# A change to a kernel

A Trainium2 kernel in raw Bass. Each change is traced through the code before it is run; then its result is given, and at the end why.

## The inputs

From the reference program:

~~~python
D_MODEL = 1024
BATCH = 1
SEQ = 512
DEPTH = 1
CHUNK = 64
Q_BLOCK = 128
NORM_EPS = 1e-6
MLA_HEADS = 8
MLA_Q_RANK = 384
MLA_KV_RANK = 256
MLA_NOPE = 64
MLA_ROPE = 32
MLA_QK_DIM = MLA_NOPE + MLA_ROPE
MLA_V = 64
ROPE_THETA = 10000.0
FOX_HEADS = 8
FOX_HEAD_DIM = 64
FOX_WIDTH = FOX_HEADS * FOX_HEAD_DIM
SSM_HEADS = 16
SSM_HEAD_DIM = 64
SSM_INNER = SSM_HEADS * SSM_HEAD_DIM
SSM_GROUPS = 2
SSM_STATE = 128
SSM_CONV = 4
SSM_XBC = SSM_INNER + 2 * SSM_GROUPS * SSM_STATE
D_FF = 2816
FFN_CONV = 3
N_BRANCH = 3
MLA_OUT = MLA_HEADS * MLA_V
MLA_IN = MLA_Q_RANK + MLA_KV_RANK + MLA_ROPE
FOX_IN = 3 * FOX_WIDTH + FOX_HEADS
SSM_IN = SSM_INNER + SSM_XBC + SSM_HEADS
GATE_IN = N_BRANCH * D_MODEL
D_IN = MLA_IN + FOX_IN + SSM_IN + GATE_IN
PLE_DIM = 256
BRANCH_WIDTH = D_MODEL // 2
N_BRANCH_2 = 4
SG_BLOCK = 128
SG_GROUPS = 4
SG_WIDTH = BRANCH_WIDTH
GLA_HEADS = 4
GLA_DK = 64
GLA_DV = BRANCH_WIDTH // GLA_HEADS
GLA_RANK = 16
GLA_TAU = 16.0
ATT_HEADS = 8
ATT_BAND = 9
def setup_inputs(seed=0):
    out = dict(first_inputs(seed))
    for name, value in second_inputs(seed + 1).items():
        if name != "x":
            out[name + "_2"] = value
    return out
def setup_inputs(seed=0):
    import zlib
    import numpy as np
    out = dict(_drawn_inputs(seed))
    spreads = {}
    factors = {'norm_mix_g': 3.041,
     'b_gate': 8.0,
     'mla_q_norm_g': 8.0,
     'mla_kv_norm_g': 8.0,
     'mla_q_gain': 8.0,
     'mla_k_gain': 8.0,
     'fox_q_gain': 8.0,
     'fox_k_gain': 8.0,
     'ssm_conv_b': 22.78,
     'ssm_D': 180.979,
     'ssm_norm_g': 20.242,
     'norm_ffn_g': 3.566,
     'ffn_conv_b': 7.219,
     'sg_ln_g_2': 42.073,
     'sg_ln_b_2': 172.765,
     'gla_b_a_2': 5.881,
     'gla_norm_g_2': 37.459,
     'conv_dw_b_2': 19.132,
     'conv_ln_g_2': 145.233,
     'conv_ln_b_2': 200.0,
     'b_gate_2': 29.6,
     'norm3_g_2': 200.0,
     'b_ple_gate_2': 200.0,
     'norm1_g_2': 2.783,
     'sg_b_2': 29.363,
     'gla_w_a2_2': 3.502,
     'att_rel_bias_2': 24.466,
     'norm2_g_2': 8.0,
     'p_2': 8.0,
     'w_ple_gate_2': 8.0,
     'w_ple_2': 8.0}
    for name, (base, spread) in spreads.items():
        noise = np.random.default_rng([zlib.crc32(name.encode()), seed]).standard_normal(out[name].shape)
        drawn = base * np.exp(spread * noise) if base else spread * noise
        out[name] = __import__('jax').numpy.asarray(drawn.astype(out[name].dtype))
    for name, factor in factors.items():
        out[name] = (out[name] * factor).astype(out[name].dtype)
    return out
~~~

## The kernel

This version passes the check below. Parts that the changes do not touch are left out, as marked.

~~~python
from contextlib import ExitStack
import numpy as np
import concourse.bass as bass
from concourse import mybir
F32 = mybir.dt.float32
F32R = mybir.dt.float32r
I32 = mybir.dt.int32
ALU = mybir.AluOpType
ACT = mybir.ActivationFunctionType
AX = mybir.AxisListType.X
P = 128
# ... lines 12 to 19 stand in the diff
    KT = DM // P
    ROPE = 32
    NOPE = 64
    DQ = NOPE + ROPE
    HEADS = 8
    HD = 64
    SH = A["ssm_D"].shape[1]
    QR = A["mla_w_uq"].shape[1]
# ... lines 28 to 34 stand in the diff
    STEPS = 4 * NT
    PAIR_BANK = 7
# ... lines 37 to 42 left out
    first, second = ([(n, *x) for x in branch_order(4)] for n in range(2))
# ... lines 44 to 49 left out
    stages = STAGES if STOP is None else STAGES[:STAGES.index(STOP) + 1]
    with ExitStack() as ctx:
        def sb(name, shape, dt=F32):
            return ctx.enter_context(nc.sbuf_tensor(name, shape, dt))
        def sem(name):
            return ctx.enter_context(nc.semaphore(name))
        with ExitStack() as again:
            spare_r = again.enter_context(nc.sbuf_tensor("spare_r", [P, NT * DM], F32R))
        X = sb("X", [P, NT, DM])
# ... lines 59 to 68 left out
        AREA = 25600
        WH = sb("WH", [P, RING, SLAB], F32R)
        with ExitStack() as again:
            WL = again.enter_context(nc.sbuf_tensor("WL", [P, RING, SLAB], F32R))
        W = sb("W", [P, RING, SLAB])
        with ExitStack() as again:
            arena_r = again.enter_context(nc.sbuf_tensor("arena_r", [P, AREA], F32R))
        with ExitStack() as again:
            again.enter_context(nc.sbuf_tensor("before_slots", [P, 14336], F32))
            slots_r = again.enter_context(nc.sbuf_tensor("slots_r", [P, 8192], F32R))
# ... lines 79 to 102 left out
        ps = [ctx.enter_context(nc.psum_tensor(f"ps{i}", [P, 512], F32)) for i in range(NB)]
        def split_at(off, *shape):
            return at(off, *shape, area=arena_r)
# ... lines 106 to 131 left out
        def plain(ap):
            return ap.bitcast(F32)
        def at(off, *shape, area=None):
            n = int(np.prod(shape))
            v = (arena if area is None else area)[:, off:off + n]
            if len(shape) == 1:
                return v
            names = "abcd"[:len(shape)]
            return v.rearrange(f"p ({' '.join(names)}) -> p {' '.join(names)}",
                               **{c: s for c, s in zip(names, shape)})
        def bc(ap, shape):
            return ap.to_broadcast(shape)
        pe_done = sem("pe_done")
        bank_free = [sem(f"bank_free{b}") for b in range(NB)]
        slab_in = [sem(f"slab_in{b}") for b in range(RING)]
        slab_hi = sem("slab_hi")
        slab_lo = sem("slab_lo")
        slab_piece = sem("slab_piece")
        hi_ready = sem("hi_ready")
# ... lines 151 to 200 left out
        acc_ready = sem("acc_ready")
        act_ready = sem("act_ready")
        y_split = sem("y_split")
        sum_ready = sem("sum_ready")
        prod_ready = sem("prod_ready")
# ... lines 206 to 209 left out
        h_ready = sem("h_ready")
# ... lines 211 to 222 left out
        pool_zero = sem("pool_zero")
# ... lines 224 to 239 left out
        b11_in, b12_in, b21_in, b22_in = sem("b11_in"), sem("b12_in"), sem("b21_in"), sem("b22_in")
        f1_in = [sem(f"f1_in{j}") for j in range(4)]
        t1_made, t2_made, t3_made, t4_made = sem("t1_made"), sem("t2_made"), sem("t3_made"), sem("t4_made")
        part_done = sem("part_done")
        chain_read = sem("chain_read")
        squared = sem("squared")
        s1_made, s2_made, s3_made, s4_made = sem("s1_made"), sem("s2_made"), sem("s3_made"), sem("s4_made")
        form_hi = sem("form_hi")
        a_forms, b_forms, c_forms = sem("a_forms"), sem("b_forms"), sem("c_forms")
# ... lines 249 to 257 left out
        def win(c0, c1, name="w_in"):
            return A[name][0, :, c0:c1].rearrange("(k p) n -> p k n", p=P)
# ... lines 260 to 280 left out
        def band_p():
            q = at(18432, 2560)
            return by_tile(q[:, 0:256], q[:, 256:768], q[:, 768:1536], q[:, 1536:2560])
# ... lines 284 to 315 left out
        def pcol(name, k, n=1):
            return par[:, col[name] + k:col[name] + k + n]
        HOME, DONE = {}, {}
        slabs = []
        release = []
        stage_slabs = []
# ... lines 322 to 328 left out
        BIAS = 14336
        GLU, CONV = 23040, 6144
        first_params = [p for p in place if p[1] < P]
        slab_of = {}
        def use(eng, name):
            eng.wait_ge(pe_done, DONE[name])
            return ps[HOME[name][0]]
        def freed(ins, name):
            ins.then_inc(bank_free[HOME[name][0]], 1)
        def taken(eng, name):
            eng.wait_ge(bank_free[HOME[name][0]], HOME[name][1] + 1)
# ... lines 340 to 344 left out
        CHUNKS, PAIRS, FORMS = 4, 4, 7
        PARTS = [("P1", 0, "A", "b11", 0, 0), ("P5", 3, "C", "t1", 2, 1), ("P2", 1, "B", "b21", 0, 0),
                 ("P6", 4, "A", "t2", 0, 1), ("P3", 6, "C", "b22", 0, 1), ("P7", 5, "A", "t3", 2, 1),
                 ("P4", 2, "A", "t4", 2, 0)]
        PART_BANKS = {"A": 0, "B": 2, "C": 4}
        FORM_HI, FORM_LO, RAW_SLOTS, RELU, SQ = 0, 7168, 14336, 22528, 23552
        XN_OF = {4: (RAW_SLOTS, RAW_SLOTS + 4096)}
        raw_of, f2_slabs = {}, []
# ... lines 353 to 368 left out
        def part_end(c, name, t=1):
            return part_done, 14 * c + 2 * [p[0] for p in PARTS].index(name) + t + 1
# ... lines 371 to 376 stand in the diff
        @block.tensor
        def _(pe):
# ... lines 379 to 393 left out
            def slab(kt, cols, *pieces):
                i = len(slabs)
                slabs.append((kt, cols, pieces))
# ... lines 397 to 402 stand in the diff
            def product(out_, st, mv, first, last, chained=False):
                pe.matmul(out_, st[0], mv[0], start=first, stop=False, skip_group_check=chained)
                pe.matmul(out_, st[0], mv[1], start=False, stop=False, skip_group_check=chained)
                return pe.matmul(out_, st[1], mv[0], start=False, stop=last, skip_group_check=chained)
# ... lines 407 to 484 left out
            def norm(tag, n):
                norm_now[:] = [tag, n, [0, 0]]
                norm_half(0)
# ... lines 488 to 802 left out
            def pe_down(tag, name, k0, kn, need):
                full = A[name][0].rearrange("(k p) n -> p k n", p=P)
                ht = pair(0, kn)
                asked = [0]
                def src(k, t):
                    if asked[0] <= k:
                        pe.wait_ge(h_ready, need - kn + k + 1)
                        asked[0] = k + 1
# ... lines 811 to 825 stand in the diff
                        c = 2576 + 512 * i + 256 * j
                        w = slab(KT, 256, win(c, c + 256, "w_in_2"))
# ... lines 828 to 998 left out
            def pe_ple():
# ... lines 1000 to 1023 left out
                for t in range(NT):
                    b = bank(("pg", t, 1))
                    for k in range(KT):
                        if t == 0 and k == 4:
                            ws.append(slab(4, 512, full[:, 4:8, 512:1024]))
                        mm = product(b[:, :], hnt(k, t), [x[:, k % 4, :] for x in ws[k // 4]], k == 0, k == KT - 1)
                    mm.then_inc(pe_done, 1)
                slab_read()
# ... lines 1032 to 1040 stand in the diff
            for s in stages:
                program[s]()
# ... lines 1043 to 1045 left out
        def _(sp):
# ... lines 1047 to 1072 left out
            def chunk_weights(c):
# ... lines 1074 to 1088 left out
                sp.wait_ge(*part_end(c - 1, "P3"))
                second_weights(c, "b11", b11_in)
                sp.wait_ge(*part_end(c - 1, "P7"))
                second_weights(c, "b12", b12_in)
                sp.wait_ge(*part_end(c - 1, "P4"))
# ... lines 1094 to 1100 stand in the diff
                        chunk_weights(c)
# ... lines 1102 to 1105 left out
                if i == 1:
                    xr = A["x"][0].rearrange("(t p) d -> p t d", p=P)
                    for t in range(2, NT):
                        sp.dma_start(X[:, t, :], xr[:, t, :]).then_inc(x_in[t], 16)
                    for ap, start, n in first_params[1:]:
                        sp.dma_start(rows[start % P:start % P + n, start // P, 0:ap.shape[1]], ap)\
# ... lines 1112 to 1118 stand in the diff
                for ap in pieces:
                    n = ap.shape[-1]
                    sp.dma_start(dst[:, :, c:c + n], ap).then_inc(slab_in[i % RING], 16)
# ... lines 1122 to 1135 left out
        def _(pool):
            chain = [0]
            def link(ins):
                chain[0] += 1
                ins.then_inc(pool_chain, 1)
                pool.wait_ge(pool_chain, chain[0])
# ... lines 1142 to 1203 left out
            def attention(first, steps, p):
                for step in range(steps):
                    pool.wait_ge(sums_inverted, first + step + 1)
                    s = 2 * (step % STEPS) + 1
# ... lines 1208 to 1214 stand in the diff
            def pool_norm1():
                pool.wait_ge(rel_tab, 1)
                pool.dma_start(rel_dram, at(512, 640)[0:HEADS, :]).then_inc(rel_out, 16)
                pool.wait_ge(rel_out, 16)
            def pool_convin():
# ... lines 1220 to 1223 left out
                bias = at(BIAS, HEADS, 512)
                for h in range(HEADS):
# ... lines 1226 to 1232 stand in the diff
                boundary(pool, gpsimd_end, k)
        @block.scalar
        def _(act):
# ... lines 1236 to 1238 left out
            def split(upto):
                while made[0] < min(upto + 1, len(slabs)):
# ... lines 1241 to 1247 stand in the diff
                        if what < 4:
                            act.wait_ge(f1_in[what], 16 * c)
                        else:
                            arrived(c, PARTS[what - 4][3])
                    else:
# ... lines 1253 to 1258 stand in the diff
                else:
                    act.wait_ge({"t1": t1_made, "t2": t2_made, "t3": t3_made, "t4": t4_made}[source], c + 1)
# ... lines 1261 to 1271 left out
            def result(name):
                split(slab_of[name] + 1)
                return use(act, name)
            def link(ins):
                chain[0] += 1
                ins.then_inc(act_chain, 1)
                act.wait_ge(act_chain, chain[0])
# ... lines 1279 to 1293 left out
            def act_norm(n, gain, tag=None):
# ... lines 1295 to 1300 stand in the diff
                    cols = slice(half * S // 2, (half + 1) * S // 2)
# ... lines 1302 to 1305 left out
                if tag is None:
# ... lines 1307 to 1318 left out
                        square(t, n)
# ... lines 1320 to 1326 stand in the diff
                    if t == NT - 1:
# ... lines 1328 to 1336 stand in the diff
                for now in range(steps + LAG):
                    if now < steps:
                        tag, j, pair, t = step_of(tags, now)
# ... lines 1340 to 1465 left out
                def silu(c):
                    act.wait_ge(acc_ready, c + 1)
                    dst = acc[:, c % 3, :] if c < 8 else BC[:, c - 8, :]
                    act.activation(dst, acc[:, c % 3, :], ACT.Silu).then_inc(act_ready, 1)
# ... lines 1470 to 1561 left out
                        rows_high("G2", n)
                    gate_out("G2", n, kind, cc, j)
# ... lines 1564 to 1592 stand in the diff
                    for c in range(4):
                        b = result((name, c))
                        src = backwards(b[:, :]) if name == "aq" else in_tiles(b[:, :])
# ... lines 1596 to 1714 left out
                def high(i, first, n):
                    src = raw[:, 1 + first:1 + first + n, :].rearrange("p a b -> p (a b)")
                    act.activation(form(i, first, n, "hi"), src, ACT.Copy).then_inc(form_hi, 1)
# ... lines 1718 to 1741 left out
            def act_ple():
# ... lines 1743 to 1763 left out
                for t in range(NT):
# ... lines 1765 to 1773 left out
                    act.activation(stat2[:, t:t + 1], stat2[:, t:t + 1], ACT.Sqrt, bias=stat[:, t:t + 1],
                                   scale=1.0 / DM).then_inc(norm_root, 1)
                    if t < NT - 1:
                        act.activation(stat2[:, 24 + t:25 + t], ones[:, 0:1], ACT.Sigmoid)
            program = {
# ... lines 1779 to 1787 stand in the diff
            }
            for k, s in enumerate(stages):
# ... lines 1790 to 1794 left out
        def _(dve):
# ... lines 1796 to 1799 left out
            def split(upto):
                while made[0] < min(upto + 1, len(slabs)):
                    j = made[0]
# ... lines 1803 to 1808 stand in the diff
                        if what >= 4:
                            sums_of(c, PARTS[what - 4][3])
# ... lines 1811 to 1816 stand in the diff
                if source in ("b21", "t2"):
                    dve.wait_ge(t4_made, c + 1)
                if source in ("b22", "t2"):
                    dve.wait_ge(t1_made, c + 1)
# ... lines 1821 to 1837 left out
            def result(name):
                split(slab_of[name] + 1)
                return use(dve, name)
            def copied(name):
                split(slab_of[name] + 1)
                taken(dve, name)
            def high():
                highs[0] += 1
                dve.wait_ge(hi_ready, highs[0])
# ... lines 1847 to 1851 left out
            def link(ins):
                chain[0] += 1
                ins.then_inc(dve_chain, 1)
                dve.wait_ge(dve_chain, chain[0])
# ... lines 1856 to 1905 left out
            def dve_norm(n, gain, tag=None):
# ... lines 1907 to 1922 left out
                if tag is None:
# ... lines 1924 to 1937 left out
                    lows(1)
# ... lines 1939 to 1952 stand in the diff
                    for t in range(NT):
# ... lines 1954 to 1956 left out
                lows(0, 0, KT // 2)
# ... lines 1958 to 1964 stand in the diff
                def least(step):
                    tag, j, pair, t = step_of(tags, step)
# ... lines 1967 to 1994 left out
                    src = backwards(b[:, :]) if tag == "band" else in_tiles(b[:, :])
# ... lines 1996 to 2098 left out
                freed(dve.tensor_scalar(Ka[:, :, :, HD + 1], f, -1.0, None, ALU.mult), "FT")
# ... lines 2100 to 2350 left out
            def add(tag, t, half):
                b = result((tag, t, half))
                sl = slice(half * 512, (half + 1) * 512)
                freed(dve.tensor_tensor(X[:, t, sl], X[:, t, sl], b[:, :], ALU.add), (tag, t, half))
            def dve_add(tag):
# ... lines 2356 to 2389 stand in the diff
                    split(i + 1)
# ... lines 2391 to 2567 left out
                def sum3(c):
                    s = chunk_slots(c)
                    dve.wait_ge(b22_in, 16 * (c + 1))
                    dve.wait_ge(b12_in, 16 * (c + 1))
                    dve.wait_ge(*slab_before(c, "t3"))
                    dve.tensor_tensor(raw_slot(s["t3"])[0], raw_slot(s["b22"])[0], raw_slot(s["b12"])[0], ALU.subtract)\
                        .then_inc(t3_made, 1)
# ... lines 2575 to 2579 left out
                    dve.tensor_tensor(raw_slot(s["t2"])[0], raw_slot(s["t3"])[0], raw_slot(s["b11"])[0], ALU.add)\
# ... lines 2581 to 2584 left out
                    dve.tensor_tensor(raw_slot(s["b12"])[0], raw_slot(s["b22"])[0], raw_slot(s["t2"])[0], ALU.subtract)\
                        .then_inc(t1_made, 1)
                def sum4(c):
                    s = chunk_slots(c)
                    dve.wait_ge(b21_in, 16 * (c + 1))
                    dve.wait_ge(*slab_before(c, "t4"))
                    dve.wait_ge(t2_made, c + 1)
                    dve.tensor_tensor(raw_slot(s["t4"])[0], raw_slot(s["b21"])[0], raw_slot(s["t2"])[0], ALU.subtract)\
                        .then_inc(t4_made, 1)
                def square(i, tile):
                    dve.wait_ge(squared, 2 * i + tile + 1)
                def low(i, first, n, made_ready):
                    highs2[0] += 1
                    dve.wait_ge(form_hi, highs2[0])
                    src = raw[:, 1 + first:1 + first + n, :].rearrange("p a b -> p (a b)")
                    dve.tensor_tensor(form(i, first, n, "lo"), src, plain(form(i, first, n, "hi")), ALU.subtract)\
                        .then_inc(made_ready, 1)
# ... lines 2602 to 2662 left out
            def dve_ple():
# ... lines 2664 to 2695 left out
                for t in range(NT):
# ... lines 2697 to 2705 left out
                    dve.tensor_scalar(X[:, t, :], xf[:, t, :], stat2[:, t:t + 1], None, ALU.mult).then_inc(x_ready, 1)
# ... lines 2707 to 2715 stand in the diff
            for k, s in enumerate(stages):
# ... lines 2717 to 2738 left out
~~~

## The check

Each version is built for the chip and then run in the instruction-level simulator with its race detector on. The run must end, and the outputs must be finite and agree with the reference within bounds. A version can fail by a data race, a semaphore race, a deadlock, NaN or inf, wrong values, a read of memory that it has not written, or a refusal by the build. The simulator fills memory that was never written with NaN and refuses most reads of bytes that still belong to an earlier tile. The race detector takes semaphore waits and drains, with what follows from them, as order. Queue order serves between TensorE's matmuls and transposes, except in the row-tile case below; on another engine it does not order a compute instruction's write after an earlier compute instruction's read, whatever the distance. It also counts as data races, when nothing orders them, two engines on one PSUM bank and 32-partition quadrant, reads included; two matmuls from different row tiles of one tiling mode into one bank and quadrant; and two Pool instructions in which different Q7 cores both read or both write the same 16 partitions, the cores being counted from each operand's start partition. A wait on an engine's compute instruction covers its earlier compute instructions. Most reads of SBUF or PSUM bytes last written under another tensor's name are refused, padding included.

## Change 1, to the kernel above

~~~diff
--- before.py
+++ after.py
@@ -12,8 +12,24 @@
 EPS = 1e-6
 NEG = -1e30
 STOP = None
-STAGES = ["init", "mla", "ssm", "gates1", "wout1", "ffn1a", "down1a", "ffn1b", "down1b",
+STAGES = ["init", "mla", "ssm", "gates1", "wout1", "ffn1",
           "convin", "band", "sgu", "gla", "gates2", "wout2", "ffn2", "ple"]
+class Seven:
+    def __init__(self, tag, pairs, sem, hi, lo):
+        self.tag, self.pairs, self.hi, self.lo, self.first = tag, pairs, hi, lo, []
+        self.b11_in, self.b12_in = sem(tag + "_b11_in"), sem(tag + "_b12_in")
+        self.b21_in, self.b22_in = sem(tag + "_b21_in"), sem(tag + "_b22_in")
+        self.t1_made, self.t2_made = sem(tag + "_t1_made"), sem(tag + "_t2_made")
+        self.t3_made, self.t4_made = sem(tag + "_t3_made"), sem(tag + "_t4_made")
+        self.part_done, self.chain_read = sem(tag + "_part_done"), sem(tag + "_chain_read")
+        self.s1_made, self.s2_made = sem(tag + "_s1_made"), sem(tag + "_s2_made")
+        self.s3_made, self.s4_made = sem(tag + "_s3_made"), sem(tag + "_s4_made")
+        self.form_hi = sem(tag + "_form_hi")
+        self.a_forms, self.b_forms, self.c_forms = sem(tag + "_a_forms"), sem(tag + "_b_forms"), sem(tag + "_c_forms")
+    def before(self, c):
+        return sum(self.pairs[:c])
+    def chunk(self, i):
+        return max(c for c in range(len(self.pairs)) if self.before(c) <= i)
 def build(nc, A, out):
     S, DM = A["x"].shape[1:]
     NT = S // P
@@ -28,7 +44,6 @@
     KVR = A["mla_w_ukv"].shape[1]
     DFF = A["ffn_w_down"].shape[1]
     FT = DFF // P
-    FA = FT // 2 + 1
     RING = 3
     SLAB = 256 * KT
     NB = 8
@@ -371,6 +386,26 @@
         def form(i, first, n, area):
             off = (FORM_HI if area == "hi" else FORM_LO) + (i % PAIRS) * FORMS * 256 + first * 256
             return at(off, 256 * n, area=arena_r)
+        def part_end_of(g, c, name, t=1):
+            return g.part_done, 14 * c + 2 * [p[0] for p in PARTS].index(name) + t + 1
+        def form_of(g, i, first, n, area):
+            off = (g.hi if area == "hi" else g.lo) + (i - g.before(g.chunk(i))) * FORMS * 256 + first * 256
+            return at(off, 256 * n, area=arena_r)
+        F1 = Seven("dn1", [2, 3, 3, 3], sem, 0, 5376)
+        tap_made = sem("tap_made")
+        F1_BLOCKS = {"b21": 14336, "t4": 14336, "b11": 15872, "b12": 17408, "t1": 17408, "b22": 18944}
+        F1_T3, F1_PAIR, F1_CONV, F1_ACC = 12800, 10752, 20480, 22544
+        F1_N = 1536
+        part_of = {}
+        def part_raw(c, source):
+            if source == "t2":
+                return W[:, (F1.first[c] - 3) % RING, 0:F1_N]
+            return at(F1_T3 if source == "t3" else F1_BLOCKS[source], F1_N)
+        def part_low(c, source):
+            if source in ("b21", "t2", "t3"):
+                return WL[:, (F1.first[c] - {"b21": 1, "t2": 2, "t3": 3}[source]) % RING, 0:F1_N]
+            off = F1_BLOCKS[source] - RAW_SLOTS
+            return slots_r[:, off:off + F1_N]
         NORMS = {0: 0, 1: 1, 2: 2, 3: 3, 4: 4, "final": 5}
         SSQ = {0: 0, "ssm": 4, 1: 8, 2: 12, 3: 16, 4: 20, "final": 24}
         block = ctx.enter_context(nc.Block())
@@ -397,6 +432,8 @@
                 release.append(None)
                 pe.wait_ge(slab_lo, i + 1)
                 low = WL[:, i % RING, :] if i not in raw_of else raw_slot(raw_of[i])[1]
+                if i in part_of:
+                    low = part_low(part_of[i][0], PARTS[part_of[i][1]][3])
                 return [w[:, 0:kt * cols].rearrange("p (k n) -> p k n", k=kt) for w in (WH[:, i % RING, :], low)]
             def slab_read():
                 release[-1] = (pe_done, len(DONE))
@@ -811,15 +848,56 @@
                     return [h[:, k, t * P:(t + 1) * P] for h in ht]
                 for half in range(2):
                     gemm_t_long(tag, full, 512 * half, src, half, k0, kn)
-            def pe_ffn1(i0, i1):
-                for i in range(i0, i1):
-                    c = i * P
-                    w = slab(KT, 256, win(c, c + P, "ffn_w_up"), win(DFF + c, DFF + c + P, "ffn_w_up"))
-                    if i == 0:
-                        gemm_f_by_halves(("up", i), w, 2)
-                    else:
-                        gemm_f(("up", i), w, KT, 0, 2, hn)
-                    slab_read()
+            def pe_ffn1():
+                done = 0
+                for c in range(len(F1.pairs)):
+                    for i in range(done, min(FT, 2 * F1.before(c + 1) + 1)):
+                        w = slab(KT, 256, win(i * P, i * P + P, "ffn_w_up"), win(DFF + i * P, DFF + i * P + P, "ffn_w_up"))
+                        if i == 0:
+                            gemm_f_by_halves(("up", i), w, 2)
+                            ring[:] = [6, 7, 2, 3]
+                        else:
+                            gemm_f(("up", i), w, KT, 0, 2, hn)
+                        slab_read()
+                        done = i + 1
+                    down_parts(c)
+                ring[:] = list(range(NB))
+            def down_parts(c):
+                F1.first.append(len(slabs))
+                pairs, last = F1.pairs[c], c == len(F1.pairs) - 1
+                asked = {}
+                def part_slab(m):
+                    part_of[len(slabs)] = (c, m)
+                    return slab(pairs, 512)
+                def products(m, w, ks):
+                    name, f, group, source, t0, cols = PARTS[m]
+                    forms = F1.a_forms if f == 0 else F1.b_forms if f <= 3 else F1.c_forms
+                    for t in range(2):
+                        if ks[0] == 0 and name in ("P1", "P5", "P2"):
+                            bank((F1.tag, c, group, t), counted=False, pinned=PART_BANKS[group] + t)
+                        elif ks[0] == 0:
+                            pe.wait_ge(F1.chain_read, 8 * c + {"P6": 0, "P3": 2, "P7": 4, "P4": 6}[name] + t + 1)
+                        b = ps[PART_BANKS[group] + t]
+                        for k in ks:
+                            if t == 0:
+                                pe.wait_ge(forms, F1.before(c) + k + 1)
+                            st = [form_of(F1, F1.before(c) + k, f, 1, h)[:, t * P:(t + 1) * P] for h in ("hi", "lo")]
+                            mm = product(b[:, :], st, [x[:, k, :] for x in w],
+                                         k == 0 and name in ("P1", "P5", "P2"), k == pairs - 1, True)
+                        if ks[-1] == pairs - 1:
+                            mm.then_inc(F1.part_done, 1)
+                    if ks[-1] == pairs - 1:
+                        release[F1.first[c] + m] = part_end_of(F1, c, name)
+                products(0, part_slab(0), range(pairs))
+                m = 1
+                if last:
+                    ws = [part_slab(1), part_slab(2)]
+                    for ks in (range(pairs - 1), range(pairs - 1, pairs)):
+                        for j in range(2):
+                            products(1 + j, ws[j], ks)
+                    m = 3
+                for m in range(m, len(PARTS)):
+                    products(m, part_slab(m), range(pairs))
             def pe_band():
                 for i, name in enumerate(("aq", "ak")):
                     for j in range(2):
@@ -1032,9 +1110,7 @@
             program = {
                 "init": lambda: (pe_init(), norm("n1", 0)), "mla": pe_mla,
                 "ssm": pe_ssm, "gates1": pe_gates1,
-                "wout1": lambda: (pe_wout("wo1", "w_out", 8, 8192), norm("n2", 1)), "ffn1a": lambda: pe_ffn1(0, FA),
-                "down1a": lambda: pe_down("dn1a", "ffn_w_down", 0, FA, FA), "ffn1b": lambda: pe_ffn1(FA, FT),
-                "down1b": lambda: (pe_down("dn1b", "ffn_w_down", FA, FT - FA, FT), norm("n3", 2)),
+                "wout1": lambda: (pe_wout("wo1", "w_out", 8, 8192), norm("n2", 1)), "ffn1": lambda: (pe_ffn1(), norm("n3", 2)),
                 "convin": pe_convin, "band": pe_band, "sgu": pe_sgu, "gla": pe_gla, "gates2": pe_gates2,
                 "wout2": lambda: (pe_wout("wo2", "w_out_2", 16, 0), norm("n4", 3)), "ffn2": lambda: (pe_ffn2(), norm("n5", 4)), "ple": pe_ple,
             }
@@ -1094,7 +1170,25 @@
                 second_weights(c, "b22", b22_in)
                 sp.wait_ge(*release[f2_slabs[11 * c]])
                 first_weights(c, 3)
+            down1 = A["ffn_w_down"][0].rearrange("(k p) n -> p k n", p=P)
+            def down_blocks(c):
+                if c == 0:
+                    sp.wait_ge(pe_done, DONE["n2", 1, KT // 2 - 1])
+                else:
+                    sp.wait_ge(*part_end_of(F1, c - 1, "P4"))
+                pairs = F1.pairs[c]
+                for name, loaded_sem in (("b22", F1.b22_in), ("b12", F1.b12_in), ("b11", F1.b11_in), ("b21", F1.b21_in)):
+                    k0, n0 = 2 * F1.before(c) + int(name[1]) - 1, 512 * (int(name[2]) - 1)
+                    dst = at(F1_BLOCKS[name], pairs * 512).rearrange("p (k n) -> p k n", k=pairs)
+                    sp.dma_start(dst, down1[:, k0:2 * F1.before(c + 1):2, n0:n0 + 512]).then_inc(loaded_sem, 16)
+            ffn1_first = stage_slabs[stages.index("ffn1") - 1] + 1
             for i, (kt, cols, pieces) in enumerate(slabs):
+                if i == ffn1_first + 3:
+                    down_blocks(0)
+                if i - 10 in F1.first[:-1]:
+                    down_blocks(F1.first.index(i - 10) + 1)
+                if i in part_of:
+                    continue
                 if i in f2_slabs[3:]:
                     c, j = divmod(f2_slabs.index(i), 11)
                     if j == 0 or (c, j) == (0, 4):
@@ -1112,7 +1206,9 @@
                             .then_inc(first_params_in, 16)
                 if i == RING:
                     parameters()
-                if i >= RING:
+                if i - 7 in F1.first:
+                    sp.wait_ge(*release[i - 4])
+                elif i >= RING:
                     sp.wait_ge(*release[i - RING])
                 dst = W[:, i % RING, 0:kt * cols].rearrange("p (k n) -> p k n", k=kt)
                 c = 0
@@ -1208,7 +1304,7 @@
                     pool.tensor_scalar(weights(p, s), weights(p, s), rowinv[:, s:s + 1], None, ALU.mult)\
                         .then_inc(odd_weights_ready, 1)
             def pool_ffn1():
-                pool.memset(at(12288, 4, 516)[:, :, 0:2], 0.0).then_inc(pool_zero, 1)
+                pool.memset(at(F1_CONV, 4, 516)[:, :, 0:2], 0.0).then_inc(pool_zero, 1)
             def pool_gla():
                 pool.memset(at(16384, NT, 2, 256), 0.0).then_inc(pool_zero, 1)
                 pool.memset(at(8192, 4, S), 0.0).then_inc(pool_zero, 1)
@@ -1226,7 +1322,7 @@
                     src = bass.AP(rel_dram.tensor, h * 640, [[1, P], [1, 512]])
                     pool.dma_start(bias[:, h, :], src).then_inc(rel_tiles, 16)
                 pool.memset(at(GLU, 4, 542)[:, :, 0:30], 0.0).then_inc(pool_zero, 1)
-            program = {"init": lambda: (pool_init(), pool_norm1()), "mla": pool_heads, "band": lambda: attention(2 * STEPS, STEPS, band_p()), "ssm": pool_ssm, "ffn1a": pool_ffn1, "gla": pool_gla, "convin": pool_convin}
+            program = {"init": lambda: (pool_init(), pool_norm1()), "mla": pool_heads, "band": lambda: attention(2 * STEPS, STEPS, band_p()), "ssm": pool_ssm, "ffn1": pool_ffn1, "gla": pool_gla, "convin": pool_convin}
             for k, s in enumerate(stages):
                 if s in program:
                     program[s]()
@@ -1241,7 +1337,12 @@
                     j = made[0]
                     n = slabs[j][0] * slabs[j][1]
                     src = W[:, j % RING, :]
-                    if j in raw_of:
+                    if j in part_of:
+                        c, m = part_of[j]
+                        act.wait_ge(*release[j - RING])
+                        src = part_raw(c, PARTS[m][3])
+                        block_ready(c, PARTS[m][3])
+                    elif j in raw_of:
                         c, what = divmod(f2_slabs.index(j), 11)
                         act.wait_ge(*release[j - RING])
                         src = raw_slot(raw_of[j])[0]
@@ -1253,6 +1354,11 @@
                         act.wait_ge(slab_in[j % RING], 16 * loaded(j))
                     act.activation(WH[:, j % RING, 0:n], src[:, 0:n], ACT.Copy).then_inc(slab_hi, 1)
                     made[0] += 1
+            def block_ready(c, source):
+                if source[0] == "b":
+                    act.wait_ge({"b11": F1.b11_in, "b21": F1.b21_in, "b22": F1.b22_in}[source], 16 * (c + 1))
+                else:
+                    act.wait_ge({"t1": F1.t1_made, "t2": F1.t2_made, "t3": F1.t3_made, "t4": F1.t4_made}[source], c + 1)
             def arrived(c, source):
                 if source[0] == "b":
                     act.wait_ge({"b11": b11_in, "b21": b21_in, "b22": b22_in}[source], 16 * (c + 1))
@@ -1295,6 +1401,8 @@
                 def added(t):
                     if tag == "ffn2":
                         taken(act, ("dn2", CHUNKS - 1, "C" if t < 2 else "A", t % 2))
+                    elif tag == "ffn1":
+                        taken(act, (F1.tag, len(F1.pairs) - 1, "C" if t < 2 else "A", t % 2))
                     else:
                         taken(act, (tag, t, 1))
                 def evict(half):
@@ -1320,7 +1428,7 @@
                     split(1)
                     evict(1)
                     return
-                if tag != "ffn2":
+                if tag not in ("ffn1", "ffn2"):
                     act_only_splits(tag)
                 act.activation(hb[:, 7:8], ones[:, 0:1], ACT.Sqrt)
                 for t in range(NT):
@@ -1328,9 +1436,9 @@
                         evict(0)
                     added(t)
                     square(t, n)
-                    if tag == "ffn2" and t == 1:
-                        split(stage_slabs[-2] + 1)
-                split(stage_slabs[-2] + 2 if tag == "ffn2" else slab_of[tag, 0, 1] + 2)
+                    if tag in ("ffn1", "ffn2") and t == 1:
+                        split(stage_slabs[stages.index(tag)] + 1)
+                split(stage_slabs[stages.index(tag)] + 2 if tag in ("ffn1", "ffn2") else slab_of[tag, 0, 1] + 2)
                 evict(1)
             def attention(tags, first, p, pts, beside_scores=None):
                 steps = len(tags) * STEPS
@@ -1564,29 +1672,60 @@
             def act_only_splits(tag):
                 for half in range(2):
                     split(slab_of[tag, 0, half] + 1)
-            def act_ffn1(i0, i1):
-                raw, acc, p, hh = at(12288, 2, 2, 516), at(14352, 2, 2, S), at(16400, 2, S), split_at(0, i1 - i0, S)
+            def act_ffn1():
+                raw, acc, q = at(F1_CONV, 2, 2, 516), at(F1_ACC, 2, 2, S), at(F1_PAIR, 8, 256)
                 act.wait_ge(pool_zero, 3)
                 n0 = 12
-                def silu(i):
+                def high(i, first, n):
+                    src = q[:, 1 + first:1 + first + n, :].rearrange("p a b -> p (a b)")
+                    act.activation(form_of(F1, i, first, n, "hi"), src, ACT.Copy).then_inc(F1.form_hi, 1)
+                def tap(i, c):
+                    b = use(act, (("up", i), c))
+                    k = i + c * FT
+                    if i >= 2:
+                        act.wait_ge(acc_ready, n0 + 2 * (i - 2) + c + 1)
+                    freed(act.activation(raw[:, i % 2, c, 2:2 + S], b[:, :], ACT.Copy), (("up", i), c))
+                    if i >= 2:
+                        act.wait_ge(prod_ready, i - 1)
+                    taken(act, (("up", i), c))
+                    act.activation(acc[:, i % 2, c, :], raw[:, i % 2, c, 0:S], ACT.Identity,
+                                   scale=pcol("ffn_w0", k), bias=pcol("ffn_b", k)).then_inc(tap_made, 1)
+                def forms(i):
+                    pair = i // 2
+                    c = F1.chunk(pair)
+                    if i % 2 == 0:
+                        act.wait_ge(prod_ready, i + 1)
+                        if c > 0 and pair == F1.before(c):
+                            act.wait_ge(*part_end_of(F1, c - 1, "P1"))
+                        high(pair, 0, 1)
+                    else:
+                        act.wait_ge(F1.s1_made, pair + 1)
+                        high(pair, 1, 3)
+                        act.wait_ge(F1.s4_made, pair + 1)
+                        high(pair, 4, 3)
+                c = 0
+                for i in range(FT):
+                    n, p = slab_of[("up", i), 1], F1.first[c]
+                    last = c == len(F1.pairs) - 1
+                    split(n + 2 if n < p - 1 else p + 1 if last else p + 2)
+                    tap(i, 0)
+                    tap(i, 1)
                     act.wait_ge(acc_ready, n0 + 2 * i + 1)
                     act.activation(acc[:, i % 2, 0, :], acc[:, i % 2, 0, :], ACT.Silu).then_inc(act_ready, 1)
-                def high(i):
-                    act.wait_ge(prod_ready, i + 1)
-                    act.activation(hh[:, i - i0, :], p[:, i % 2, :], ACT.Copy).then_inc(hi_ready, 1)
-                for i in range(i0, i1 + 2):
-                    if i < i1:
-                        for c in range(2):
-                            b = result((("up", i), c))
-                            if i >= 2:
-                                act.wait_ge(acc_ready, n0 + 2 * (i - 2) + c + 1)
-                            freed(act.activation(raw[:, i % 2, c, 2:2 + S], b[:, :], ACT.Copy), (("up", i), c))
-                            if i == i1 - 1 and c == 0:
-                                split(slab_of[("up", i), c] + 2)
-                    if i0 <= i - 1 < i1:
-                        silu(i - 1)
-                    if i - 2 >= i0:
-                        high(i - 2)
+                    if n < p - 1:
+                        forms(i)
+                    if n == p - 2:
+                        split(p + 1)
+                    if n == p - 1:
+                        if last:
+                            forms(i)
+                            split(p + 3)
+                        else:
+                            split(p + 3)
+                            forms(i)
+                        for m in range(4, 9 if not last else 7):
+                            split(p + m)
+                        c += 1
             def act_band():
                 QT, KT_, V = at(8192, 4, S), at(10240, 4, S), at(12288, NT, 512)
                 for name, dst, sc in (("aq", QT, -HD ** -0.5), ("ak", KT_, 1.0)):
@@ -1779,9 +1918,7 @@
                 "init": lambda: (act_init(), act_norm(0, "mix_g")), "mla": act_mla,
                 "ssm": act_ssm, "gates1": act_gates1,
                 "wout1": lambda: act_norm(1, "ffn_g", "wo1"),
-                "ffn1a": lambda: act_ffn1(0, FA),
-                "down1a": lambda: act_only_splits("dn1a"), "ffn1b": lambda: act_ffn1(FA, FT),
-                "down1b": lambda: act_norm(2, "norm1", "dn1b"), "convin": act_convin, "band": act_band, "sgu": act_sgu,
+                "ffn1": lambda: (act_ffn1(), act_norm(2, "norm1", "ffn1")), "convin": act_convin, "band": act_band, "sgu": act_sgu,
                 "gla": act_gla, "gates2": act_gates2,
                 "wout2": lambda: act_norm(3, "norm2", "wo2"),
                 "ffn2": lambda: (act_ffn2(), act_norm(4, "norm3", "ffn2")), "ple": act_ple,
@@ -1803,6 +1940,10 @@
                     n = slabs[j][0] * slabs[j][1]
                     dve.wait_ge(slab_hi, j + 1)
                     raw, low = W[:, j % RING, :], WL[:, j % RING, :]
+                    if j in part_of:
+                        c, m = part_of[j]
+                        raw, low = part_raw(c, PARTS[m][3]), part_low(c, PARTS[m][3])
+                        block_free(c, PARTS[m][3])
                     if j in raw_of:
                         raw, low = raw_slot(raw_of[j])
                         c, what = divmod(f2_slabs.index(j), 11)
@@ -1811,6 +1952,19 @@
                     dve.tensor_tensor(low[:, 0:n], raw[:, 0:n], plain(WH[:, j % RING, 0:n]),
                                       ALU.subtract).then_inc(slab_lo, 1)
                     made[0] += 1
+            def block_free(c, source):
+                p = F1.first[c]
+                if source == "b11":
+                    dve.wait_ge(F1.t2_made, c + 1)
+                if source == "b21":
+                    dve.wait_ge(*release[p - 1])
+                if source == "b22":
+                    dve.wait_ge(F1.t1_made, c + 1)
+                if source == "t2":
+                    dve.wait_ge(*release[p - 2])
+                    dve.wait_ge(F1.t4_made, c + 1)
+                if source == "t3":
+                    dve.wait_ge(slab_lo, p + 4)
             def sums_of(c, source):
                 if source == "b11":
                     dve.wait_ge(t2_made, c + 1)
@@ -1939,14 +2093,14 @@
                     return
                 if n == 1:
                     dve.wait_ge(x_again, 16)
-                if tag == "ffn2":
-                    add_part = dve_ffn2()
+                if tag in ("ffn1", "ffn2"):
+                    add_part = dve_ffn1() if tag == "ffn1" else dve_ffn2()
                     for m in (5, 6):
                         for t in range(2):
-                            add_part(CHUNKS - 1, m, t)
+                            add_part(len(F1.pairs) - 1 if tag == "ffn1" else CHUNKS - 1, m, t)
                             if m == 5:
                                 made(t)
-                    split(stage_slabs[-2] + 1)
+                    split(stage_slabs[stages.index(tag)] + 1)
                 else:
                     for t in range(NT):
                         add(tag, t, 0)
@@ -1958,7 +2112,7 @@
                 made(NT - 2)
                 lows(0, KT // 2, KT)
                 made(NT - 1)
-                split(stage_slabs[-2] + 2 if tag == "ffn2" else slab_of[tag, 0, 1] + 2)
+                split(stage_slabs[stages.index(tag)] + 2 if tag in ("ffn1", "ffn2") else slab_of[tag, 0, 1] + 2)
                 lows(1)
             def attention(tags, first, p, pts, mask, dst, beside_scores=None):
                 steps = len(tags) * STEPS
@@ -2356,34 +2510,121 @@
                 for half in range(2):
                     for t in range(NT):
                         add(tag, t, half)
-            def dve_ffn1(i0, i1):
-                raw, acc, p = at(12288, 2, 2, 516), at(14352, 2, 2, S), at(16400, 2, S)
-                hh, hl = split_at(0, i1 - i0, S), split_at((i1 - i0) * S, i1 - i0, S)
-                for i in range(i0, i1 + 2):
-                    if i < i1:
-                        for c in range(2):
-                            k = i + c * FT
-                            y, r = acc[:, i % 2, c, :], raw[:, i % 2, c, :]
-                            copied((("up", i), c))
-                            if i >= 2:
-                                dve.wait_ge(prod_ready, i - 1)
-                            link(dve.tensor_scalar(y, r[:, 0:S], pcol("ffn_w0", k), pcol("ffn_b", k), ALU.mult, ALU.add))
-                            link(dve.scalar_tensor_tensor(y, r[:, 1:1 + S], pcol("ffn_w1", k), y, ALU.mult, ALU.add))
-                            dve.scalar_tensor_tensor(y, r[:, 2:2 + S], pcol("ffn_w2", k), y, ALU.mult, ALU.add)\
-                                .then_inc(acc_ready, 1)
-                            if i == i1 - 1 and c == 0:
-                                split(slab_of[("up", i), c] + 2)
-                    if i0 <= i - 1 < i1:
-                        dve.wait_ge(act_ready, 12 + i)
-                        dve.wait_ge(acc_ready, 12 + 2 * i)
-                        if i >= 3:
-                            dve.wait_ge(h_ready, i - 2)
-                        dve.tensor_tensor(p[:, (i - 1) % 2, :], acc[:, (i - 1) % 2, 0, :],
-                                          acc[:, (i - 1) % 2, 1, :], ALU.mult).then_inc(prod_ready, 1)
-                    if i - 2 >= i0:
-                        high()
-                        dve.tensor_tensor(hl[:, i - 2 - i0, :], p[:, i % 2, :], plain(hh[:, i - 2 - i0, :]),
-                                          ALU.subtract).then_inc(h_ready, 1)
+            def dve_ffn1():
+                raw, acc, q = at(F1_CONV, 2, 2, 516), at(F1_ACC, 2, 2, S), at(F1_PAIR, 8, 256)
+                A21, A11, A12, A22, S1, S2, S3, S4 = [q[:, j, :] for j in range(8)]
+                form_highs = [0]
+                def taps(i):
+                    for c in range(2):
+                        k = i + c * FT
+                        y, r = acc[:, i % 2, c, :], raw[:, i % 2, c, :]
+                        dve.wait_ge(tap_made, 2 * i + c + 1)
+                        link(dve.scalar_tensor_tensor(y, r[:, 1:1 + S], pcol("ffn_w1", k), y, ALU.mult, ALU.add))
+                        dve.scalar_tensor_tensor(y, r[:, 2:2 + S], pcol("ffn_w2", k), y, ALU.mult, ALU.add)\
+                            .then_inc(acc_ready, 1)
+                def gated(i):
+                    dve.wait_ge(act_ready, 12 + i + 1)
+                    dve.wait_ge(acc_ready, 12 + 2 * i + 2)
+                    dst = q[:, 0:2, :][:, ::-1, :] if i % 2 == 0 else q[:, 2:4, :]
+                    g = acc[:, i % 2].rearrange("p c (a b) -> p c a b", a=2)
+                    dve.tensor_tensor(dst, g[:, 0], g[:, 1], ALU.mult).then_inc(prod_ready, 1)
+                    dve.wait_ge(prod_ready, i + 1)
+                def low(i, first, n, made_ready):
+                    form_highs[0] += 1
+                    dve.wait_ge(F1.form_hi, form_highs[0])
+                    src = q[:, 1 + first:1 + first + n, :].rearrange("p a b -> p (a b)")
+                    dve.tensor_tensor(form_of(F1, i, first, n, "lo"), src, plain(form_of(F1, i, first, n, "hi")),
+                                      ALU.subtract).then_inc(made_ready, 1)
+                def forms(i):
+                    pair = i // 2
+                    if i % 2 == 0:
+                        if pair > 0:
+                            dve.wait_ge(F1.c_forms, pair)
+                        dve.tensor_tensor(S3, A11, A21, ALU.subtract).then_inc(F1.s3_made, 1)
+                        low(pair, 0, 1, F1.a_forms)
+                        return
+                    dve.tensor_tensor(S1, A21, A22, ALU.add).then_inc(F1.s1_made, 1)
+                    dve.wait_ge(F1.s1_made, pair + 1)
+                    dve.tensor_tensor(S2, S1, A11, ALU.subtract).then_inc(F1.s2_made, 1)
+                    dve.wait_ge(F1.s2_made, pair + 1)
+                    dve.tensor_tensor(S4, A12, S2, ALU.subtract).then_inc(F1.s4_made, 1)
+                    dve.wait_ge(F1.s3_made, pair + 1)
+                    dve.wait_ge(F1.s4_made, pair + 1)
+                    low(pair, 1, 3, F1.b_forms)
+                    low(pair, 4, 3, F1.c_forms)
+                def block(c, source):
+                    return part_raw(c, source)[:, 0:512 * F1.pairs[c]]
+                def sum3(c):
+                    dve.wait_ge(F1.b22_in, 16 * (c + 1))
+                    dve.wait_ge(F1.b12_in, 16 * (c + 1))
+                    dve.tensor_tensor(block(c, "t3"), block(c, "b22"), block(c, "b12"), ALU.subtract)\
+                        .then_inc(F1.t3_made, 1)
+                def sums21(c):
+                    dve.wait_ge(F1.b11_in, 16 * (c + 1))
+                    dve.wait_ge(*release[F1.first[c] - 3])
+                    dve.wait_ge(F1.t3_made, c + 1)
+                    dve.tensor_tensor(block(c, "t2"), block(c, "t3"), block(c, "b11"), ALU.add).then_inc(F1.t2_made, 1)
+                    dve.wait_ge(F1.t2_made, c + 1)
+                    dve.tensor_tensor(block(c, "t1"), block(c, "b22"), block(c, "t2"), ALU.subtract)\
+                        .then_inc(F1.t1_made, 1)
+                def sum4(c):
+                    dve.wait_ge(slab_lo, F1.first[c] + 3)
+                    dve.wait_ge(F1.t2_made, c + 1)
+                    dve.tensor_tensor(block(c, "t4"), block(c, "b21"), block(c, "t2"), ALU.subtract)\
+                        .then_inc(F1.t4_made, 1)
+                def add_part(c, m, t):
+                    name, f, group, source, t0, cols = PARTS[m]
+                    sl = slice(512 * cols, 512 * cols + 512)
+                    dve.wait_ge(*part_end_of(F1, c, name, t))
+                    if name in ("P1", "P5") and c > 0:
+                        taken(dve, (F1.tag, c - 1, "B", t))
+                        taken(dve, (F1.tag, c - 1, "A", t))
+                    elif name not in ("P1", "P5"):
+                        dve.wait_ge(F1.chain_read, 8 * c + {"P2": 0, "P6": 2, "P3": 4, "P7": 4, "P4": 6}[name] + t + 1)
+                    b = ps[PART_BANKS[group] + t]
+                    ins = dve.tensor_tensor(X[:, t0 + t, sl], X[:, t0 + t, sl], b[:, :], ALU.add)
+                    if name in ("P2", "P3", "P4"):
+                        freed(ins, (F1.tag, c, group, t))
+                    else:
+                        ins.then_inc(F1.chain_read, 1)
+                def add_parts(c, m):
+                    for t in range(2):
+                        add_part(c, m, t)
+                c = 0
+                for i in range(FT):
+                    n, p = slab_of[("up", i), 1], F1.first[c]
+                    last = c == len(F1.pairs) - 1
+                    if n < p - 1:
+                        split(n + 2)
+                    if n == p - 4 and c > 0:
+                        sum3(c)
+                    if n == p - 3 and c == 0:
+                        sum3(c)
+                    if n == p - 3:
+                        sums21(c)
+                    if n == p - 1 and not last:
+                        split(p + 2)
+                        sum4(c)
+                    taps(i)
+                    gated(i)
+                    if n < p - 1:
+                        forms(i)
+                    if n == p - 2:
+                        split(p + 1)
+                    if n == p - 1:
+                        if last:
+                            forms(i)
+                            split(p + 2)
+                            sum4(c)
+                        add_parts(c, 0)
+                        split(p + 3)
+                        if not last:
+                            forms(i)
+                        for m in range(1, 7 if not last else 5):
+                            add_parts(c, m)
+                            split(p + m + 3 if not last else min(p + m + 3, p + 6))
+                        c += 1
+                return add_part
             def dve_band():
                 bias = at(BIAS, HEADS, 512)
                 for i in range(slab_of["aq", 0], slab_of["av", NT - 1, 0]):
@@ -2707,9 +2948,7 @@
             program = {
                 "init": lambda: (dve_init(), dve_norm(0, "mix_g")), "mla": dve_mla,
                 "ssm": dve_ssm, "gates1": dve_gates1, "wout1": lambda: dve_norm(1, "ffn_g", "wo1"),
-                "ffn1a": lambda: dve_ffn1(0, FA),
-                "down1a": lambda: dve_add("dn1a"), "ffn1b": lambda: dve_ffn1(FA, FT),
-                "down1b": lambda: dve_norm(2, "norm1", "dn1b"), "convin": dve_convin, "band": dve_band, "sgu": dve_sgu,
+                "ffn1": lambda: dve_norm(2, "norm1", "ffn1"), "convin": dve_convin, "band": dve_band, "sgu": dve_sgu,
                 "gla": dve_gla, "gates2": dve_gates2, "wout2": lambda: dve_norm(3, "norm2", "wo2"),
                 "ffn2": lambda: dve_norm(4, "norm3", "ffn2"), "ple": dve_ple,
             }
~~~

### Trace

1. The hunks, in diff order.
   - STAGES merges four stages into "ffn1". `Seven` adds 18 semaphores.
   - FA goes. `F1` has pairs [2,3,3,3], with arena areas and slot helpers `part_raw`/`part_low`.
   - PE `slab` picks another low operand.
   - `pe_ffn1`/`down_parts`: ring [6,7,2,3], with pinned banks A=0,1, B=2,3, C=4,5.
   - SP: `down_blocks`, skipped part slabs, and a different release for slab first+7.
   - Pool: the zero memset moves to F1_CONV.
   - ACT: split, `block_ready`, norm, `act_ffn1`.
   - DVE: split, `block_free`, norm, `dve_ffn1`.
   - The program tables.

2. Space. Forms hi 0–5376 (3·7·256), lo 5376–10752, q 10752–12800, t3 12800–14336, b21/t4 14336–15872, b11 –17408, b12/t1 –18944, b22 –20480, conv 20480–22544, acc 22544–24592, below AREA 25600. `slots_r` covers 14336–22528, so every in-place low fits. Nothing overlaps inside the stage.

3. Algebra. `q[:, 0:2, :][:, ::-1, :]` puts token half 0 in slot 1 (A11) and half 1 in slot 0 (A21); odd tiles give A12, A22. S1=A21+A22, S2=S1−A11, S3=A11−A21, S4=A12−S2. t3=B22−B12, t2=t3+B11, t1=B22−t2=B12−B11, t4=B21−t2. The adds give C11=P1+P2, C12=(P1+P6)+(P5+P3), C22=P5+(P1+P6+P7), C21=P1+P6+P7+P4, with the sign carried in t4. Rows `k0:2*before(c+1):2` yield exactly `pairs` rows for both parities. The values are right.

4. Slab numbers. Up tiles per chunk: 0–4, 5–10, 11–16, 17–21. Hence p1=p0+13, p2=p1+13, p3=p2+12. `down_blocks(c+1)` sits at p+10, i.e. p1−3, p2−3, p3−2.

5. Does sum3 for c>0 at n=p−4 hang on blocks not yet requested? At n=p0+9, SP's DMA at p0+10 waits only P4 of chunk 0, whose adds DVE has already passed. SP reaches it once slab p0+9 is sent (release[p0+6]). For c=3, n=p2+8 against request p2+10: the same. No cycle.

6. Weight slots. W and WL share bytes, as the allocation order indicates. t2 raw goes to slot p%3 after `release[F1.first[c] - 3]`. t2's low goes to slot (p+1)%3 after `release[p - 2]` and t4_made; b21's low goes to (p+2)%3 after `release[p - 1]`; t3's low overwrites t2 raw after slab_lo ≥ p+4, which is t2's own low. Refill: slab p+7 uses slot (p+1)%3, read by P6, and waits `release[i - 4]`=release[p+3]=P6. Slab p+8 waits P7, after P2's read; p+9 waits P4, after P7's read. All close, with each byte rewritten under the name that reads it.

7. In-place lows. b11 waits t2_made; b22 waits t1_made; t1 overwrites b12 after t3_made; t4 overwrites b21 after slab_lo p+3. ACT's raw reads precede through slab_hi. A next-chunk sum3 writing t3 after DVE's old read of t3 is ordered by slab_lo → PE → part_done P4 → SP DMA → b22_in.

8. Are forms overwritten early? The straddling tile (i=4, pair 2, chunk 1) writes only form 0 of position 0, after part_end P1 of chunk 0. Forms 1–3 follow s1_made, which DVE raises after add_parts through P4. DVE's lo write follows form_hi, hence P1. Closed.

9. q reuse. gated(even) writes slots 0,1: earlier readers S1, S2, S3 and low(0) are covered by the s-waits, and ACT's read by form_hi. S3 waits c_forms ≥ pair, which covers low(1..3) and low(4..6) before gated(odd) writes slots 2,3. Closed.

10. Taps. The ACT copy into raw waits acc_ready of tile i−2; its Identity reads raw after `taken(act, ...)`, the copy's own completion; acc is rewritten after prod_ready ≥ i−1. DVE waits tap_made, so the Pool zeros are ordered through ACT's pool_zero wait. `gated` waits both act_ready and acc_ready, and the counts 12+… match the old code.

11. PSUM. The Trainium skill says a second group's `first_mm` clears the bank's bits; here P1, P5, P2 start in separate banks and the chained parts do not start. chain_read per chunk: P1 1–2, P5 3–4, P6 5–6, P7 7–8, matching the offsets 0,2,4,6. P2 frees banks 2,3 on DVE while up tiles free them on ACT, but each occupancy follows the previous free. X read-modify-writes: P1 after B of c−1, P5 after A of c−1, P6 after P5, which trails P3 of c−1, P4 after P7. Ordered.

12. Deadlock around n=p−1. DVE split(p+2) needs release[p−1]; PE's tile p−1 needs banks freed by tap(i−2), already done. ACT then taps, and DVE goes through taps and gated. ACT split(p+3) needs P1, whose lows and a_forms are done. P2's banks come from that tap. DVE's final split(p+9) needs ACT's next split(n+2)=p+9, which waits only P4. In the last chunk, P5 and P2 run k=0,1 first, then k=2 after b_forms reaches 11; DVE runs forms(21) before split(p+2), and ACT serves forms before split(p+3). No cycle.

13. Norm after the stage. `made(t)` for tiles 0,1 runs after P7's add, while P4 still reads forms and t4 at 14336–15872. The default place for normalised rows is left out, as are `boundary` (ordering the memset at 20480) and the definitions of `loaded` and `bank`; no printed line contradicts them. SP's first blocks wait for an "n2" product, the counterpart on entry. hi_ready and h_ready lose producers and consumers together. The total of semaphores cannot be formed.

14. Weighing: the riskiest new access is t2 raw in a ring slot together with the lows in foreign slots; `release[p - 2]`, slab_lo p+4 and `release[i - 4]` close it. Hidden layout for the norm rows and the reversed operand remain small risks. The forecast is that the version runs to the end with right values.

Verdict before the run: it passes the check (chance of passing: 73 in 100).

### Result

The version failed with a data race.

~~~text
RaceCondition: Single-core race (core 0)
WRITE(WH) without proper synchronization with prior op READ(WH) which is PE instruction #3355, but this WRITE is only synchronized with PE instructions through #3346.
Prior Instruction I-4096 :  PE Matmult out=[dt.float32@ps5_set:[[512, 128], [1, 512]]] in=[dt.float32r@WH_set+2048:[[6144, 128], [1, 512]], dt.float32r@arena_r_set+7040:[[25600, 128], [1, 128]]] start_tensor_calc=False stop_tensor_calc=False tile_size=(128, 128) tile_position=(0, 0) 
Current Instruction I-12351 : ACT Activation wait:S[slab_in1]>=336 out=[dt.float32r@WH_set+2048:[[6144, 128], [1, 2048]]] in=[dt.float32@W_set+2048:[[6144, 128], [1, 2048]], 0, 1, 0] func=ActivationFunctionType.Copy  update:S[slab_hi]++1
~~~

## Trying a fix

The message sets ACT's write of `WH` slot 1, an up slab of 2048 columns, against PE #3355, a read of that slot into `ps5`. `arena_r` offset 7040 is 5376 + 6·256 + 128: the low half of form 6 at pair 0, second token tile, so the reader is P3, slab p+4. The writer is slab p+7, in the same slot. The changed SP line makes p+7 wait `release[i - 4]`, which is P6, the reader of t2's low in those bytes of `WL`. P6 ends at #3346; six matmuls of P3's first tile and three of its second give #3355, so this is chunk 0 with two pairs. `W` is free after P6, but `WH` only after P3. ACT alone lacks that wait; adding it there keeps SP's early load. Slabs p+8 and p+9 already wait P7 and P4.

~~~diff
--- before.py
+++ after.py
@@ -1353,4 +1353,6 @@
                     else:
                         act.wait_ge(slab_in[j % RING], 16 * loaded(j))
+                    if j - 7 in F1.first:
+                        act.wait_ge(*release[j - RING])
                     act.activation(WH[:, j % RING, 0:n], src[:, 0:n], ACT.Copy).then_inc(slab_hi, 1)
                     made[0] += 1
~~~

For slab p+7, `release[j - RING]` is P3's end on `part_done`, so ACT rewrites the slot only after its last read, in all four chunks. P3 needs slab p+4, its forms and the read of P5, none of which waits for slab p+7, so no cycle arises. No semaphore or byte is added. The remaining risk is a second fault hidden so far, chiefly the left-out place of the normalised rows while P4 still reads t4 at 14336. Chance of passing: 68 in 100.

The patched version passed the check.

The run confirms that the added wait closes the race and that nothing later stops the check; the patched version was not run on a chip. The patch cures the fault. It gives up only ACT's copy of slab p+7 beside P3's reads; SP's early load stays. Putting `release[i - RING]` back on SP's line would order the same write, but would give up that load. The forecast's worry about the left-out normalised rows was a guess, and the check found no fault there.

## Why change 1 failed

The rule comes from the check and from the Trainium skill's architecture page, which says engines synchronise only through semaphores: a write on one engine must be ordered after the last read on the other, by its own wait or by what follows from other waits. Before the change SP waited `release[i - RING]` for every ordinary slab, so ACT's `slab_in` wait also implied that the `WH` reader was done. A chip run, not run here, could feed P3 the next tile's weights.

The trace in hindsight. Step 6 went wrong: "slab p+7 uses slot (p+1)%3, read by P6, and waits `release[i - 4]`=release[p+3]=P6". That holds for `W` and `WL` but not for `WH`, so the "All close" that follows is false. The step looked at the low part in `WL` and took the slot as free. The slot's other buffer, `WH`, was never checked. The printed `return` in the PE's `slab` reads `WH[:, i % RING, :]` for every slab, part slabs included, and ACT's `else` branch showed only the `slab_in` wait before the `WH` write.

Step 14 carried the error into the forecast: `release[i - 4]` does close the access that it names, the low in a foreign slot, but the weighing left out `WH`. Step 6's waits for p+8 (P7) and p+9 (P4) recount correctly, as do the slab numbers of step 4.

To carry over. When a change loosens a load's wait because the buffer being loaded is free earlier, check every other buffer of the same ring slot whose writer was ordered only through that load's semaphore, here `WH` written by ACT after `slab_in`.
